# A change to a kernel

A Trainium2 kernel in raw Bass for eight cores. Each change is traced through the code before it is run; then its result is given, and at the end why.

## The inputs

From the reference program:

~~~python
D_MODEL = 1024
BATCH = 1
SEQ = 512
DEPTH = 2
Q_BLOCK = 128
SB_HEADS = 8
SB_HEAD_DIM = 64
MLA_HEADS = 8
MLA_NOPE_DIM = 64
MLA_ROPE_DIM = 32
MLA_V_DIM = 64
MLA_Q_RANK = 768
MLA_KV_RANK = 256
ROPE_THETA = 10000.0
CONV_WIDTH = D_MODEL
CONV_K = 3
D_FF = 2816
LN_EPS = 1e-5
RMS_EPS = 1e-6
DEEPNORM_ALPHA = (2 * DEPTH) ** 0.25
DEEPNORM_BETA = (8 * DEPTH) ** -0.25
N_EVEN = (DEPTH + 1) // 2
N_ODD = DEPTH // 2
SB_WIDTH = SB_HEADS * SB_HEAD_DIM
MLA_WIDTH = MLA_HEADS * MLA_V_DIM
MIX_IN_SPLITS = (SB_WIDTH, 2 * SB_WIDTH, 3 * SB_WIDTH,
                 3 * SB_WIDTH + MLA_Q_RANK, 3 * SB_WIDTH + MLA_Q_RANK + MLA_KV_RANK)
MIX_IN_WIDTH = 3 * SB_WIDTH + MLA_Q_RANK + MLA_KV_RANK + MLA_ROPE_DIM
kernel_name = "hybrid_stickbreak_mla_shortconv_macaron"
_drawn_inputs = setup_inputs
def setup_inputs(seed: int = 0) -> dict:
    key = jax.random.key(seed)
    ks = jax.random.split(key, 16)
    n = lambda k, shape: jax.random.normal(k, shape, jnp.float32)
    mix_out_in = SB_WIDTH + MLA_WIDTH
    return {
        "x": n(ks[0], (BATCH, SEQ, D_MODEL)),
        "ln_g": 1.0 + 0.02 * n(ks[1], (DEPTH, 3, D_MODEL)),
        "ln_b": 0.02 * n(ks[2], (DEPTH, 3, D_MODEL)),
        "ffn_w_gate": _dense(ks[3], (DEPTH, 2, D_MODEL, D_FF), D_MODEL),
        "ffn_w_up": _dense(ks[4], (DEPTH, 2, D_MODEL, D_FF), D_MODEL),
        "ffn_w_down": _dense(ks[5], (DEPTH, 2, D_FF, D_MODEL), D_FF, DEEPNORM_BETA),
        "mix_w_in": _dense(ks[6], (N_EVEN, D_MODEL, MIX_IN_WIDTH), D_MODEL),
        "mla_q_norm_g": 1.0 + 0.02 * n(ks[7], (N_EVEN, MLA_Q_RANK)),
        "mla_w_uq": _dense(ks[8], (N_EVEN, MLA_Q_RANK, MLA_HEADS * (MLA_NOPE_DIM + MLA_ROPE_DIM)), MLA_Q_RANK),
        "mla_kv_norm_g": 1.0 + 0.02 * n(ks[9], (N_EVEN, MLA_KV_RANK)),
        "mla_w_ukv": _dense(ks[10], (N_EVEN, MLA_KV_RANK, MLA_HEADS * (MLA_NOPE_DIM + MLA_V_DIM)), MLA_KV_RANK),
        "mix_w_out": _dense(ks[11], (N_EVEN, mix_out_in, D_MODEL), mix_out_in, DEEPNORM_BETA),
        "conv_w_in": _dense(ks[12], (N_ODD, D_MODEL, 3 * CONV_WIDTH), D_MODEL),
        "conv_w": _dense(ks[13], (N_ODD, CONV_K, CONV_WIDTH), CONV_K),
        "conv_w_out": _dense(ks[14], (N_ODD, CONV_WIDTH, D_MODEL), CONV_WIDTH, DEEPNORM_BETA),
    }
def setup_inputs(seed=0):
    import zlib
    import numpy as np
    out = dict(_drawn_inputs(seed))
    spreads = {}
    factors = {'mla_q_norm_g': 8.0, 'mla_kv_norm_g': 8.0}
    for name, (base, spread) in spreads.items():
        noise = np.random.default_rng([zlib.crc32(name.encode()), seed]).standard_normal(out[name].shape)
        drawn = base * np.exp(spread * noise) if base else spread * noise
        out[name] = __import__('jax').numpy.asarray(drawn.astype(out[name].dtype))
    for name, factor in factors.items():
        out[name] = (out[name] * factor).astype(out[name].dtype)
    return out
~~~

## The kernel

This version passes the check below. Parts that the changes do not touch are left out, as marked.

~~~python
from contextlib import ExitStack
import numpy as np
import concourse.bass as bass
from concourse import mybir
F32 = mybir.dt.float32
F32R = mybir.dt.float32r
ALU = mybir.AluOpType
ACT = mybir.ActivationFunctionType
AX = mybir.AxisListType
CORES = 8
P = 128
S = 512
D = 1024
F = 2816
KT = D // P
TT = S // P
FT = F // P
HALF = D // 2
OWN = S // CORES
# ... lines 20 to 24 left out
CHUNKS = F // CHUNK
ALPHA = 4.0 ** 0.25
OWN_STAGES = 5
GAIN_ROWS = 4 * OWN_STAGES
SPLIT_STAGE = 4
# ... lines 30 to 39 left out
KV_RANK = 256
KVK = KV_RANK // P
CKV = KV_RANK + ROPE
MLA_SCALE = float(MQ) ** -0.5
# ... lines 44 to 49 stand in the diff
U_GATE_UP, U_DOWN = 0, 2 * CHUNKS
U_CQ = 3 * CHUNKS
U_QSB = U_CQ + 4
U_CKV = U_QSB + 2
# ... lines 54 to 57 left out
U_OUT = U_VSB + 2
U_FFN2 = U_OUT + 4
U_FFN3 = U_FFN2 + 3 * CHUNKS
U_CONV = U_FFN3 + 3 * CHUNKS
U_COUT = U_CONV + 12
U_FFN4 = U_COUT + 4
# ... lines 64 to 111 left out
C_IDENT = 0
# ... lines 113 to 147 left out
def build_trunk(nc, x, stream, ln_first, ln_rows, q_norm_g, kv_norm_g, taps_in, consts, out):
    with ExitStack() as ctx:
        at = [16512]
        def place(name, shape, dt, offset=None):
            size = int(np.prod(shape[1:])) * 4
            if offset is None:
                offset = at[0]
                at[0] += size + -size % 32
            return nc.alloc_sbuf_tensor_at(name, shape, dt, offset=offset)
# ... lines 157 to 171 left out
        kvg = place("kvg", [P, KV_RANK], F32)
        taps = place("taps", [P, 3, KT], F32)
        gains = place("gains", [P, HALF], F32, cst_at + 4 * C_MIXER + 4 * UNIT)
        pick = place("pick", [P, 4, R], F32, cst_at + 4 * C_MIXER + 4 * UNIT + 2048)
# ... lines 176 to 182 stand in the diff
        half_neg = place("half_neg", [P, 1], F32)
        sq_sum = place("sq_sum", [P, 1 + TT], F32)
        mean_sq = place("mean_sq", [P, 1 + TT], F32)
        rms = place("rms", [P, 1 + TT], F32)
# ... lines 187 to 189 left out
        xT = place("xT", [P, TT, 2, KT, P], F32R)
        xn = place("xn", [P, TT, D], F32)
# ... lines 192 to 254 left out
        xo_own = place("xo_own", [P, KT, OWN], F32, left_at)
        mix_own = place("mix_own", [P, KT, OWN], F32, left_at + 4224)
        hT_own = [place(f"hT_own{n}", [P, 2, OWN], F32, left_at + 4224 + 512 * n) for n in range(2)]
# ... lines 258 to 260 left out
        ps = ctx.enter_context(nc.psum_tensor("ps", [P, 8, 512], F32))
        ps_flat = ps[:].rearrange("p b n -> p (b n)")
        ident = cst[:, C_IDENT:C_IDENT + P]
# ... lines 264 to 277 left out
        half_stats = sem("half_stats")
        stats_swapped = sem("stats_swapped")
        high_moved = sem("high_moved")
        out_stored = sem("out_stored")
# ... lines 282 to 285 left out
        unit_done = sem("unit_done")
        y_done = sem("y_done")
# ... lines 288 to 297 left out
        turned = sem("turned")
# ... lines 299 to 302 left out
        x_done = sem("x_done")
# ... lines 304 to 310 left out
        dve_step = sem("dve_step")
# ... lines 312 to 394 left out
        def blocks4(u):
            return raw[RAW_SLOT[u]][:].rearrange("p (b k n) -> p b k n", b=4, k=K4)
        def tile_of(u, f):
            return h[:, u + f, :] if u % 2 == 0 else h_up[:, f, :]
        def words(u, parts):
            return [w[:, 0:WIDTH[u]].rearrange("p (k n) -> p k n", k=parts) for w in split_places(u)]
        OWN_FFNS = (U_FFN2, U_FFN3, U_FFN4)
        Y_BANKS = {1: (2, 3), 2: (4, 5), 3: (4, 5), 4: (4, 4), 5: (4, 4)}
        GAIN_BANKS = {1: (0, 1, 4, 5), 2: (0, 1, 2, 3), 3: (0, 1, 2, 3), 4: (0, 1), 5: (0, 1)}
        TURN_BANK = 6
        SPARE_BANK = 7
        UKV_BANKS = (2, 3)
        KSB_BANKS, VSB_BANKS = (3, 7, 4, 5), (4, 5)
        MLA_S_BANKS, MLA_T_BANKS, MLA_PV_BANKS = (0, 1), (6, 7), (2, 3)
        SB_PV_BANKS = (0, 1)
        CONV_TURN_BANKS = ((3, 6), (7, 0))
        ROWS = {1: R, 2: R, 3: R, 4: OWN, 5: OWN}
        block = ctx.enter_context(nc.Block())
        @block.sync
        def _(sp):
            room = {U_OUT: done(U_UQ + 2), U_OUT + 1: (q_turned, 1), U_OUT + 3: (s_done, GROUP), U_FFN2: done(U_UKV), U_CQ + 3: (left_ready, 3), U_QSB: (left_ready, 7), U_CKV + 1: (left_ready, 11),
# ... lines 416 to 419 left out
            def load_unit(u):
                s = RAW_SLOT[u]
                before = [v for v in range(u) if RAW_SLOT[v] == s]
                if before:
                    v = before[-1]
                    sp.wait_ge(*(lo_done(v) if U_DOWN <= v < U_COUT and v not in GATE_UNITS else done(v)))
                elif s >= FREED0:
                    sp.wait_ge(*done(split_last((s - FREED0) // 2)))
                if u in room:
                    sp.wait_ge(*room[u])
                if u == UNITS - 1:
                    for cut, part in zip(FIRST_CUTS, last_in):
                        sp.dma_start(raw[s][:, cut], stream[u, :, cut]).then_inc(part, 16)
                else:
                    sp.dma_start(raw[s][:, 0:WIDTH[u]], stream[u, :, 0:WIDTH[u]]).then_inc(raw_full[s], 16)
            def load_x(t):
                sp.dma_start(xn[:, t, :], x[t * P:(t + 1) * P, :]).then_inc(x_in[t], 16)
            sp.dma_start(ident, consts[:, C_IDENT:C_IDENT + P]).then_inc(ident_in, 16)
            for half, (cut, part) in enumerate(zip(FIRST_CUTS, first_in)):
                for t in (2 * half, 2 * half + 1):
                    load_x(t)
                sp.dma_start(raw[0][:, cut], stream[0, :, cut]).then_inc(part, 16)
            load_unit(1)
            load_unit(2)
            sp.dma_start(cst[:, P:C_COLS], consts[:, P:C_COLS]).then_inc(consts_in, 16)
            sp.dma_start(taps[:], taps_in).then_inc(consts_in, 16)
            for u in range(SLOTS, UNITS):
                if u == U_DOWN + 2:
                    sp.wait_ge(product_done, products(U_DOWN - 1, D_P3))
                    for t in range(TT):
                        load_x(t)
                if u not in PRE_SPLIT:
# ... lines 452 to 462 stand in the diff
                pe.matmul(dst, left[0], right[0], start=first, stop=False, **more)
                pe.matmul(dst, left[0], right[1], start=False, stop=False, **more)
                return pe.matmul(dst, left[1], right[0], start=False, stop=last, **more)
            def own_product(bank, n, left, right, first, last):
                return product3(ps[0:R, bank, 0:n], left, right, first, last)
            def own_half(half, bank, n, left, right, first, last):
# ... lines 469 to 474 stand in the diff
            def wait_unit(u):
                pe.wait_ge(*lo_done(u))
            def turn_tile(m, t):
                for kt in range(KT):
                    mm = pe.transpose(ps[:, 2 * t + kt // 4, (kt % 4) * P:(kt % 4 + 1) * P],
                                      xn[:, t, kt * P:(kt + 1) * P], ident)
                    if kt % 4 == 3:
                        mm.then_inc(turned, 1)
            def place_gains(k):
                pe.wait_ge(pick_ready, k)
                if k < SPLIT_STAGE:
# ... lines 486 to 492 left out
            def turn_own(k):
# ... lines 494 to 500 left out
                pe.wait_ge(x_done, TT + 2 * (k - 1) + 1)
# ... lines 502 to 504 left out
                mm.then_inc(turned, 1)
            def turn_second(k):
                pe.wait_ge(x_done, TT + 2 * (k - 1) + 2)
# ... lines 508 to 510 left out
                mm.then_inc(turned, 1)
            def open_units(k, u0, bank):
# ... lines 513 to 527 left out
                for kt in range(2, 4):
                    if k > 1 and kt == 3:
                        wait_unit(u0)
                    mm = own_product(bank, UNIT // 4, xo_left(kt), (hi[:, kt, :], lo[:, kt, :]), False, False)
                mm.then_inc(unit_done, 1)
# ... lines 533 to 535 left out
                for kt in range(4, 8):
                    if kt == 6:
                        wait_unit(u0 + 1)
                    mm = own_product(bank, UNIT // 4, xo_left(kt), (hi[:, kt - 4, :], lo[:, kt - 4, :]), False, kt == KT - 1)
# ... lines 540 to 550 stand in the diff
                turn_tile(t, t)
            def block_product(dst, hi, lo, block, first, last):
                for q in range(K4):
                    mm = product3(dst, (hi[:, q, :], lo[:, q, :]), (xb_hi[block][:, q, :], xb_lo[block][:, q, :]),
                                  first and q == 0, last and q == K4 - 1, skip_group_check=True)
                return mm
            def plain_quarter(u, f, k):
                bank = (1, 5)[u] + 2 * f
                dst = ps[:, bank, k * TOK:(k + 1) * TOK]
# ... lines 560 to 587 left out
            plain_quarter(0, 1, 1).then_inc(unit_done, 1)
# ... lines 589 to 593 left out
            mm.then_inc(unit_done, 1)
            def product4(u):
# ... lines 596 to 598 left out
                block_product(ps[:, product_banks(u)[2], 0:TOK], left7_hi[u % 2][:, H_A22, :, :],
                              a_lo[u % SLOTS][:, A22, :, :], "T4", False, True).then_inc(unit_done, 1)
# ... lines 601 to 626 left out
            for u in range(U_DOWN, U_CQ - 2):
# ... lines 628 to 637 left out
                mm.then_inc(unit_done, 1)
# ... lines 639 to 645 left out
            def finish_tile(t):
                for half in range(2):
                    for u in (U_CQ - 2, U_CQ - 1) if t else (U_CQ - 1,):
                        for f in range(2):
                            mm = project_down(u, t, half, f, False, u == U_CQ - 1 and f == 1)
                        if u == U_CQ - 2 and (t, half) == (TT - 1, 1):
                            mm.then_inc(unit_done, 1)
                    mm.then_inc(y_done, 1)
            def turn_next(t):
                pe.wait_ge(x_done, t + 1)
# ... lines 656 to 664 left out
            def rank_units(u0, n_units, left, between=None):
                kts = 2 * n_units
                for u in range(u0, u0 + n_units):
# ... lines 668 to 674 left out
                    mm.then_inc(unit_done, 1)
                    if between and u == u0 + 1:
                        between()
            def wide_units(u0, bank, left, between=None):
                for u in (u0, u0 + 1):
# ... lines 680 to 686 left out
                    mm.then_inc(unit_done, 1)
# ... lines 688 to 882 left out
            def out_unit(n):
# ... lines 884 to 886 left out
                for half in range(2):
# ... lines 888 to 892 left out
                    if n == 3:
                        mm.then_inc(y_done, 1)
                if n < 3:
                    mm.then_inc(unit_done, 1)
# ... lines 897 to 924 left out
            def keep_clock(n):
                for _ in range(n):
                    pe.matmul(ps[:, SPARE_BANK, 0:P], ident, ident, start=True, stop=True)
            def own_ffn(k, base, nth):
# ... lines 929 to 932 left out
                def gate_up(u, i, k0):
# ... lines 934 to 939 left out
                    mm.then_inc(unit_done, 1)
# ... lines 941 to 946 left out
                def down(i):
                    u, last = d[i], i == CHUNKS - 1
# ... lines 949 to 951 left out
                    for half in range(2):
# ... lines 953 to 958 left out
                        if last:
                            mm.then_inc(y_done, 1)
                    if not last:
                        mm.then_inc(unit_done, 1)
# ... lines 963 to 971 left out
            def last_ffn():
                a, b, d = ffn_units(U_FFN4)
                def gate_up(u, i, k0):
# ... lines 975 to 980 left out
                    mm.then_inc(unit_done, 1)
                def turn_hidden(i):
                    pe.wait_ge(ho_done, 2 * CHUNKS + i + 1)
                    for f in range(2):
                        mm = pe.transpose(ps[:, 2 + i % 2, f * OWN:(f + 1) * OWN],
                                          h_nat[i % 2][0:OWN, f * P:(f + 1) * P], ident[0:OWN, 0:OWN])
                    mm.then_inc(ho_turned, 1)
                def down(i):
                    last = i == CHUNKS - 1
                    if last:
                        w = raw[RAW_SLOT[d[i]]][:].rearrange("p (k n) -> p k n", k=2)
                    else:
                        w = wait_raw(d[i], 2)
                    pe.wait_ge(hT_ready, 2 * CHUNKS + i + 1)
                    for f in range(2):
                        if i == CHUNKS - 2 and f == 1:
# ... lines 997 to 1007 stand in the diff
                        mm.then_inc(unit_done, 1)
                for i in range(CHUNKS + 1):
                    if i < CHUNKS:
# ... lines 1011 to 1022 left out
                        down(i - 1)
            turn_own(1)
            own_ffn(2, U_FFN2, 0)
            turn_own(2)
# ... lines 1027 to 1042 stand in the diff
                    mm = pe.matmul(ps[:, CONV_TURN_BANKS[j][0], m * R:(m + 1) * R], u_nat[0:R, m * P:(m + 1) * P],
                                   halo_first, start=True, stop=True)
                mm.then_inc(ub_turned, 1)
            def turn_gate(j):
                pe.wait_ge(b_copied, j + 1)
                for c in range(2):
                    mm = pe.transpose(ps[:, CONV_TURN_BANKS[j][1], c * P:(c + 1) * P], b_nat[:, c * P:(c + 1) * P], ident)
                mm.then_inc(ub_turned, 1)
            def gate_units(u0):
                for u in (u0, u0 + 1):
# ... lines 1053 to 1058 left out
                    mm.then_inc(unit_done, 1)
# ... lines 1060 to 1085 left out
        def _(act):
            steps = [0]
            def step(inst):
                inst.then_inc(act_step, 1)
                steps[0] += 1
            def split_hi(u):
# ... lines 1092 to 1099 left out
                act.activation(split_places(u)[0][:, 0:WIDTH[u]], raw[s][:, 0:WIDTH[u]],
                               ACT.Copy).then_inc(hi_done(u)[0], 1)
            def turn_hi(m, t):
                for half in range(2):
                    act.wait_ge(turned, 2 * m + half + 1)
                    act.activation(xT[:, t, 0, 4 * half:4 * half + 4, :],
                                   ps[:, 2 * t + half, :].rearrange("p (k n) -> p k n", k=4),
                                   ACT.Copy).then_inc(xT_hi_done, 1)
            def turn_own_hi(k):
                act.wait_ge(turned_quarter, k)
                act.activation(xo_hi[:, 0:2, :], ps[:, Y_BANKS[k][0], 0:2 * R].rearrange("p (k n) -> p k n", k=2),
                               ACT.Copy).then_inc(x_hi_quarter, 1)
                act.wait_ge(turned, 4 * TT + 2 * (k - 1) + 1)
                act.activation(xo_hi[:, 2:4, :], ps[:, TURN_BANK, 0:2 * R].rearrange("p (k n) -> p k n", k=2),
                               ACT.Copy).then_inc(xT_hi_done, 1)
                act.wait_ge(turned, 4 * TT + 2 * (k - 1) + 2)
                act.activation(xo_hi[:, 4:8, :], ps[:, TURN_BANK + 1, 0:4 * R].rearrange("p (k n) -> p k n", k=4),
                               ACT.Copy).then_inc(xT_hi_done, 1)
# ... lines 1118 to 1130 stand in the diff
                if j >= 2:
                    act.wait_ge(*done(U_DOWN + j - 2))
                act.activation(left_hi[j % 2][:], h[:, 2 * j:2 * j + 2, :], ACT.Copy).then_inc(left_hi_done, 1)
            def first_block_hi(t, half):
                block = ("B11", "B21", "B12", "B22")[2 * (t // 2) + half]
                cut = slice(t % 2 * P, (t % 2 + 1) * P)
                act.wait_ge(turned, 2 * t + half + 1)
                act.activation(xb_hi[block][:, :, cut], ps[:, 2 * t + half, :].rearrange("p (k n) -> p k n", k=K4),
                               ACT.Copy).then_inc(xb_hi_done, 1)
            def first_block_copy(t, half):
                act.wait_ge(xb_ready, 2 * t + half + 1)
                block = ("B11", "B21")[half] if t < 2 else "T3"
                act.activation(xb_full[block][:, :, t % 2 * P:(t % 2 + 1) * P],
                               ps[:, 2 * t + half, :].rearrange("p (k n) -> p k n", k=K4),
                               ACT.Copy).then_inc(xb_copied, 1)
            def blocks_hi(u, dst, src, signal):
                act.activation(left7_hi[u % 2][:, dst, :, :], blocks4(u)[:, src, :, :], ACT.Copy).then_inc(signal, 1)
# ... lines 1148 to 1169 left out
            for n, block in enumerate(("T1", "T3", "T2", "T4")):
                act.wait_ge(t_made, n + 1)
                act.activation(xb_hi[block][:], xb_full[block][:], ACT.Copy).then_inc(xb_hi_done, 1)
# ... lines 1173 to 1176 left out
            def rest_high(u):
# ... lines 1178 to 1180 left out
                act.activation(left7_hi[u % 2][:, H_S1:H_S4 + 1, :, :], sums[u % 2][:], ACT.Copy).then_inc(w_hi_done, 1)
            def keep_part(u, f, k, n):
                act.wait_ge(product_done, products(u, n))
                act.activation(tile_of(u, f)[:, k * TOK:(k + 1) * TOK], ps[:, product_banks(u)[0], 0:TOK],
                               ACT.Copy).then_inc(part_kept, 1)
# ... lines 1186 to 1213 left out
            act.activation(sum_rules[:], cst[:, C_MIXER:C_MIXER + 5 * P], ACT.Copy, scale=-1.0).then_inc(rules_ready, 1)
            act.activation(penalty_r[:], cst[:, C_PEN:C_PEN + TT * R].rearrange("p (t q) -> p t q", t=TT),
                           ACT.Copy).then_inc(rules_ready, 1)
            act.wait_ge(ident_in, 16)
            act.activation(ident_r[:], ident, ACT.Copy).then_inc(rules_ready, 1)
# ... lines 1219 to 1236 left out
            act.activation(qsb_nat[0:R, :], ps[0:R, 2, :], ACT.Copy, scale=HD ** -0.5).then_inc(qsb_copied, 1)
            split_hi(U_UQ)
            act.wait_ge(cq_turned, 1)
            act.activation(cqT_hi[:], ps[:, 3, 0:QK * R].rearrange("p (k n) -> p k n", k=QK),
                           ACT.Copy).then_inc(cqT_hi_done, 1)
# ... lines 1242 to 1250 left out
            act.activation(q_nat[0:R, :, 0:HD], ps[0:R, 0, :].rearrange("p (h n) -> p h n", h=HEADS),
                           ACT.Copy).then_inc(qn_copied, 1)
            split_hi(U_UKV)
            act.wait_ge(ckv_turned, 1)
            act.activation(ckvT_hi[:], ps[:, 4:4 + KVK, :], ACT.Copy).then_inc(ckvT_hi_done, 1)
            act.activation(kT_mla[HD:MQ, :, :], ps[HD:MQ, 6, :].unsqueeze(1).broadcast_to([ROPE, HEADS, S]),
                           ACT.Copy).then_inc(kr_placed, 1)
            def keys_copy(m):
                act.wait_ge(ksb_done, m + 1)
                act.activation(kT_sb[:, m, :], ps[:, KSB_BANKS[m], :], ACT.Copy).then_inc(ksb_act, 1)
            def latent_keys_copy(m):
                act.wait_ge(kn_done, m + 1)
                for a in range(2):
                    act.activation(kT_mla[0:HD, 2 * m + a, :], ps[HD * a:HD * a + HD, UKV_BANKS[m % 2], :],
                                   ACT.Copy).then_inc(kn_act, 1)
            def latent_values_copy(t):
                act.wait_ge(mv_done, t + 1)
                act.activation(v_mla[:, t, :], ps[:, UKV_BANKS[t % 2], :], ACT.Copy).then_inc(mv_act, 1)
# ... lines 1269 to 1358 left out
            def own_ffn(k, base, nth):
                a, b, d = ffn_units(base)
                rows_n = ROWS[k]
                def hidden_hi(i):
                    act.wait_ge(ho_turned, CHUNKS * nth + i + 1)
                    act.activation(hT_hi[i % 2][:], ps[:, 2 + i % 2, 0:2 * rows_n].rearrange("p (f q) -> p f q", f=2),
                                   ACT.Copy).then_inc(hT_hi_done, 1)
# ... lines 1366 to 1385 left out
            for j in range(2):
# ... lines 1387 to 1389 left out
                if j == 0:
                    act.wait_ge(x_lo_quarter, 3)
                    act.activation(xb_own[:, 0:2, :],
                                   ps[:, Y_BANKS[3][0], 0:2 * R].rearrange("p (k n) -> p k n", k=2)[:, :, 0:OWN],
                                   ACT.Copy).then_inc(xb_copied_own, 1)
                    act.wait_ge(xT_ready, 2 * TT + 2 * (SPLIT_STAGE - 2) + 1)
                    act.activation(xb_own[:, 2:4, :],
                                   ps[:, TURN_BANK, 0:2 * R].rearrange("p (k n) -> p k n", k=2)[:, :, 0:OWN],
                                   ACT.Copy).then_inc(xb_copied_own, 1)
                    act.wait_ge(xT_ready, 2 * TT + 2 * (SPLIT_STAGE - 2) + 2)
                    act.activation(xb_own[:, 4:8, :],
                                   ps[:, TURN_BANK + 1, 0:4 * R].rearrange("p (k n) -> p k n", k=4)[:, :, 0:OWN],
                                   ACT.Copy).then_inc(xb_copied_own, 1)
# ... lines 1403 to 1405 left out
                act.activation(c_nat[0:R, :], ps[0:R, 0, :], ACT.Copy).then_inc(c_copied, 1)
# ... lines 1407 to 1412 left out
                act.activation(b_nat[:], ps[:, 2, 0:GATE], ACT.Copy).then_inc(b_copied, 1)
# ... lines 1414 to 1416 left out
            for i in range(CHUNKS):
                b = ffn_units(U_FFN4)[1]
                act.wait_ge(*done(b[i]))
                act.activation(g_nat[OWN:P, :], ps[0:OWN, i % 2, 0:CHUNK], ACT.Silu).then_inc(g_done, 1)
            swap_stats(5)
        @block.vector
        def _(dve):
            steps = [0]
            def step(inst):
                inst.then_inc(dve_step, 1)
                steps[0] += 1
            def settle():
                dve.wait_ge(dve_step, steps[0])
            def split_lo(u):
                if u >= U_COUT or u in GATE_UNITS:
                    return
                dve.wait_ge(*hi_done(u))
                cut = slice(0, WIDTH[u])
                hi, lo = split_places(u)
                dve.tensor_tensor(lo[:, cut], raw[RAW_SLOT[u]][:, cut], hi[:, cut],
                                  ALU.subtract).then_inc(lo_done(u)[0], 1)
# ... lines 1438 to 1464 left out
            def halves():
                return [slice(half * HALF, (half + 1) * HALF) for half in range(2)]
            def norm_stats(n, rows_n, t, banks, scale, stage):
                rows_ = slice(0, rows_n)
                y0 = 2 * t if stage == 0 else 2 * TT + 2 * (stage - 1)
                for half, cut in enumerate(halves()):
                    y = ps[rows_, banks[half], :]
                    dve.wait_ge(y_done, y0 + half + 1)
                    step(dve.scalar_tensor_tensor(xn[rows_, t, cut], xn[rows_, t, cut], ALPHA / scale, y,
                                                  ALU.mult, ALU.add))
# ... lines 1475 to 1481 stand in the diff
            def close_own(k, scale):
                rows_ = slice(0, ROWS[k])
                norm_stats(TT + k - 1, ROWS[k], 0, Y_BANKS[k], scale, k)
                for half, cut in enumerate(halves()):
                    dve.wait_ge(gains_placed, 4 * (k - 1) + half + 1)
                    step(dve.scalar_tensor_tensor(xn[rows_, 0, cut], xn[rows_, 0, cut], mean_var[rows_, 0:1],
                                                  ps[rows_, GAIN_BANKS[k][2 * half], :], ALU.subtract, ALU.mult))
                settle()
                dve.wait_ge(rstd_ready, TT + k)
                for half, c0, c1, signal in ((0, 0, 2 * P, x_quarter), (0, 2 * P, HALF, x_done), (1, 0, HALF, x_done)):
                    dve.wait_ge(gains_placed, 4 * (k - 1) + 2 + half + 1)
                    x_part = xn[rows_, 0, half * HALF + c0:half * HALF + c1]
                    dve.scalar_tensor_tensor(x_part, x_part, rstd[rows_, :], ps[rows_, GAIN_BANKS[k][2 * half + 1], c0:c1],
                                             ALU.mult, ALU.add).then_inc(signal, 1)
# ... lines 1496 to 1508 stand in the diff
                settle()
                dve.tensor_scalar(veps[:], mean_var[:, 1:2], LN_EPS / scale ** 2, None, ALU.add).then_inc(var_ready, 1)
                dve.wait_ge(gains_placed, placed + 1)
                step(dve.scalar_tensor_tensor(xs, xs, mean_var[:, 0:1], ps[:, GAIN_BANKS[k][0], :], ALU.subtract,
                                              ALU.mult))
# ... lines 1514 to 1521 stand in the diff
                                  ALU.subtract).then_inc(left_ready, 1)
            def first_block_lo(t, half):
                block = ("B11", "B21", "B12", "B22")[2 * (t // 2) + half]
# ... lines 1525 to 1551 left out
            for t, cut in enumerate(halves_t):
                inst = dve.tensor_tensor(xb_full["T1"][:, :, cut], turned_block(2 + t, 0), xb_full["B11"][:, :, cut],
                                         ALU.subtract)
            inst.then_inc(t_made, 1)
            for t, cut in enumerate(halves_t):
                inst = dve.tensor_tensor(xb_full["T3"][:, :, cut], turned_block(2 + t, 1), xb_full["T3"][:, :, cut],
# ... lines 1558 to 1560 left out
            for t, cut in enumerate(halves_t):
                inst = dve.tensor_tensor(xb_full["T2"][:, :, cut], turned_block(2 + t, 1), xb_full["T1"][:, :, cut],
# ... lines 1563 to 1599 left out
            def corner11(u):
# ... lines 1601 to 1603 left out
                dve.tensor_tensor(c, c, product(u, 1), ALU.add).then_inc(corner_done, 1)
            def corner22(u):
                dve.wait_ge(part_kept, kept_parts(u, K_U4))
                dve.tensor_tensor(corner(u, 1, 1), corner(u, 0, 1), product(u, 2), ALU.add).then_inc(corner_done, 1)
            def corner12(u):
                dve.wait_ge(product_done, products(u, D_P3))
                c = corner(u, 0, 1)
                dve.tensor_tensor(c, c, product(u, 3), ALU.add).then_inc(corner_done, 1)
            def corner21(u):
                dve.wait_ge(*done(u))
                c = corner(u, 1, 0)
                dve.tensor_tensor(c, c, product(u, 2), ALU.add).then_inc(corner_done, 1)
            def gate_times_up(i, f):
                dve.wait_ge(silu_done, i + 1)
                dve.wait_ge(corner_done, corners(2 * i + 1, C_21))
                dve.tensor_tensor(h[:, 2 * i + f, :], h[:, 2 * i + f, :], h_up[:, f, :], ALU.mult).then_inc(h_done, 1)
# ... lines 1620 to 1625 left out
            dve.tensor_tensor(h[:, 0:2, :], h[:, 0:2, :], ps[:, 5:8:2, :], ALU.mult).then_inc(h_done, 2)
# ... lines 1627 to 1688 left out
            def root_mean(col, n_cols, width, scale):
                rows_ = slice(0, R if col == 0 else P)
# ... lines 1691 to 1714 left out
            def rotate(x1, x2, cos, sin, out1, out2, scratch, ready):
# ... lines 1716 to 1723 left out
                dve.tensor_tensor(out2, c, d, ALU.add).then_inc(ready, 1)
# ... lines 1725 to 1732 left out
            for t in range(TT):
                dve.scalar_tensor_tensor(ckv_nat[:, t, 0:KV_RANK], ps[:, 4 + t, 0:KV_RANK], rms[:, 1 + t:2 + t],
                                         kvg[:], ALU.mult, ALU.mult).then_inc(ckv_ready, 1)
# ... lines 1736 to 1761 left out
            def stick(g):
                z = ps[:, 4 * g:4 * g + 4, 0:GW]
                dve.wait_ge(log_ready, g + 1)
                dve.scalar_tensor_tensor(sticks[g][:], z, 0.0, sticks[g][:], ALU.max, ALU.add).then_inc(stick_ready, 1)
# ... lines 1766 to 1794 left out
            def mla_norm(n):
# ... lines 1796 to 1799 left out
                dve.tensor_scalar(p, p, p_sum[0:R, n:n + 1], None, ALU.mult).then_inc(p_ready, 1)
# ... lines 1801 to 1832 left out
            stick_low(0)
            values_copy(3)
            split_lo(U_OUT + 1)
            stick(1)
# ... lines 1837 to 1845 stand in the diff
                rows_n = ROWS[k]
                def hidden_lo(i):
                    dve.wait_ge(hT_hi_done, CHUNKS * nth + i + 1)
                    dve.tensor_tensor(hT_lo[i % 2][:], ps[:, 2 + i % 2, 0:2 * rows_n].rearrange("p (f q) -> p f q", f=2),
                                      hT_hi[i % 2][:], ALU.subtract).then_inc(hT_ready, 1)
                for i in range(CHUNKS):
                    if i >= 1:
                        hidden_lo(i - 1)
                    split_lo(a[i] + SLOTS)
                    dve.wait_ge(g_done, CHUNKS * nth + i + 1)
                    dve.tensor_tensor(h_nat[i % 2][0:rows_n, :], g_nat[0:rows_n, :],
                                      ps[0:rows_n, i % 2, CHUNK:2 * CHUNK], ALU.mult).then_inc(ho_done, 1)
# ... lines 1858 to 1868 left out
            def last_ffn():
# ... lines 1870 to 1873 left out
                for i in range(CHUNKS):
# ... lines 1875 to 1877 left out
                    dve.tensor_tensor(h_nat[i % 2][0:OWN, :], g_nat[OWN:P, :], ps[OWN:P, i % 2, 0:CHUNK],
                                      ALU.mult).then_inc(ho_done, 1)
# ... lines 1880 to 1889 left out
            def conv_half(j):
# ... lines 1891 to 1907 left out
                dve.tensor_tensor(mix_own[:, GROUP * j:GROUP * (j + 1), :].rearrange("p (h c) q -> p h c q", h=2),
                                  conv_acc[:].rearrange("p (h c) q -> p h c q", h=2), gate,
                                  ALU.mult).then_inc(mix_ready, 1)
            for j in range(2):
# ... lines 1912 to 1919 left out
                dve.tensor_tensor(u_nat[0:R, :], c_nat[0:R, :], ps[0:R, 1, :], ALU.mult).then_inc(u_done, 1)
# ... lines 1921 to 1929 left out
        def _(pool):
# ... lines 1931 to 1935 left out
            def pick_rows(k):
                if k > 1:
                    pool.wait_ge(gains_placed, 4 * (k - 1) if k <= SPLIT_STAGE else 4 * (SPLIT_STAGE - 1) + 2)
                if k < SPLIT_STAGE:
                    inst = pool.tensor_copy(pick[:], ident[:, 4 * (k - 1):4 * k].unsqueeze(2).broadcast_to([P, 4, R]))
                else:
                    rows_ = ident[0:GAIN_ROWS, 4 * (k - 1):4 * k]
# ... lines 1943 to 1945 left out
            def root(n, rows_n):
                pool.wait_ge(var_ready, n + 1)
                if n >= 1:
                    pool.wait_ge(x_done, n if n <= TT else TT + 2 * (n - TT))
# ... lines 1950 to 1955 left out
            for n, (rows_n, cols) in enumerate(((R, slice(0, 1)), (P, slice(1, 1 + TT)))):
                pool.wait_ge(mean_ready, n + 1)
                for c in range(cols.start, cols.stop):
                    inst = pool.tensor_tensor(rms[0:rows_n, c:c + 1], mean_sq[0:rows_n, c:c + 1], half_neg[0:rows_n, :],
                                              ALU.pow)
                inst.then_inc(rms_ready, 1)
                if n == 0:
                    pool.wait_ge(turned, 4 * TT)
# ... lines 1964 to 1972 left out
    place = core * OWN + np.concatenate([np.arange(OWN), np.arange(-HALO, 0), np.arange(OWN, S - HALO)])
    return place % S
def shape_constants(core):
    token, query = tokens(core), core * OWN + np.concatenate([np.arange(OWN), np.arange(-HALO, 0)])
    c = np.zeros((P, C_COLS), np.float32)
    row, col = np.arange(P)[:, None], np.arange(P)[None, :]
# ... lines 1979 to 1995 left out
def weight_stream(w):
# ... lines 1997 to 2004 left out
    def put_blocks(u, m):
        for b in range(4):
            block = m[HALF * (b % 2):HALF * (b % 2 + 1), P * (b // 2):P * (b // 2 + 1)]
            stream[u, :, b * HALF:(b + 1) * HALF] = block.reshape(K4, P, P).transpose(1, 0, 2).reshape(P, -1)
    for i in range(CHUNKS):
        cut = slice(i * CHUNK, (i + 1) * CHUNK)
        put_blocks(U_GATE_UP + 2 * i, gate[0, 0][:, cut])
        put_blocks(U_GATE_UP + 2 * i + 1, up[0, 0][:, cut])
        put(U_DOWN + i, down[0, 0][cut])
    for base, layer, n in ((U_FFN2, 0, 1), (U_FFN3, 1, 0), (U_FFN4, 1, 1)):
        a, b, d = ffn_units(base)
# ... lines 2016 to 2021 stand in the diff
    mix = w["mix_w_in"][0]
    put_all(U_QSB, mix[:, 0:SB_W], D // 2)
    put_all(U_KSB, mix[:, SB_W:2 * SB_W], D // 2)
    put_all(U_VSB, mix[:, 2 * SB_W:3 * SB_W], D // 2)
    put_all(U_CQ, mix[:, 3 * SB_W:3 * SB_W + Q_RANK], 2 * P)
    put_all(U_CKV, mix[:, 3 * SB_W + Q_RANK:], D // 2)
    uq = w["mla_w_uq"][0].reshape(Q_RANK, HEADS, MQ)
    uq = np.concatenate([uq[:, :, 0:HD].reshape(Q_RANK, -1), uq[:, :, HD:].reshape(Q_RANK, -1)], axis=1)
    put_all(U_UQ, uq, 2 * P)
    ukv = w["mla_w_ukv"][0].reshape(KV_RANK, HEADS, 2 * HD)
# ... lines 2032 to 2045 left out
def kernel(**inputs):
# ... lines 2047 to 2059 left out
    for core in range(CORES):
        own = {"x_tokens": np.ascontiguousarray(x[tokens(core)]),
# ... lines 2062 to 2070 left out
~~~

## The check

Each version is built for the chip and then run in the instruction-level simulator with its race detector on. The run must end, and the outputs must be finite and agree with the reference within bounds. A version can fail by a data race, a semaphore race, a deadlock, NaN or inf, wrong values, a read of memory that it has not written, or a refusal by the build. The simulator fills memory that was never written with NaN and refuses most reads of bytes that still belong to an earlier tile.

## Change 1, to the kernel above

~~~diff
--- before.py
+++ after.py
@@ -44,6 +44,7 @@
 GROUP = HEADS // 2
 GW = GROUP * R
 GATE = SB_W // 2
+PARTS = (slice(0, 2 * P), slice(2 * P, HALF))
 PAIR = 2
 PW = PAIR * R
 MASKED = -1e30
@@ -176,7 +177,7 @@
         pick_split = place("pick_split", [GAIN_ROWS, 2, P], F32, cst_at + 4 * C_MIXER + 4 * UNIT + 2048)
         gb_at = at[0]
         gb = place("gb", [P, 2, D], F32)
-        stats = place("stats", [P, 2, 6], F32)
+        stats = place("stats", [P, 4, 6], F32)
         mean_var = place("mean_var", [P, 2], F32)
         veps = place("veps", [P, 1], F32)
         rstd = place("rstd", [P, 1], F32)
@@ -452,11 +453,12 @@
                     load_unit(u)
                 if u in LOAD_EARLY:
                     load_unit(LOAD_EARLY[u])
-            sp.wait_ge(x_done, TT + 2 * OWN_STAGES)
-            for half in range(2):
-                sp.dma_start(out[:, half * HALF:(half + 1) * HALF],
-                             xn[half * OWN:(half + 1) * OWN, 0, 0:HALF]).then_inc(out_stored, 16)
-            sp.wait_ge(out_stored, 32)
+            for n, cut in enumerate(PARTS):
+                sp.wait_ge(x_done, TT + 2 * (OWN_STAGES - 1) + n + 1)
+                for half in range(2):
+                    sp.dma_start(out[:, half * HALF + cut.start:half * HALF + cut.stop],
+                                 xn[half * OWN:(half + 1) * OWN, 0, cut]).then_inc(out_stored, 16)
+            sp.wait_ge(out_stored, 64)
         @block.tensor
         def _(pe):
             def product3(dst, left, right, first, last, **more):
@@ -469,6 +471,17 @@
                 rows_h = slice(half * OWN, (half + 1) * OWN)
                 return pe.matmul(ps[rows_h, bank, 0:n], left, right, start=first, stop=last,
                                  tile_position=(0, half * OWN), skip_group_check=True)
+            def own_part(half, bank, cut, left, right, first, last):
+                rows_h = slice(half * OWN, (half + 1) * OWN)
+                return pe.matmul(ps[rows_h, bank, cut], left, right, start=first, stop=last,
+                                 tile_position=(0, half * OWN), skip_group_check=True)
+            def close_parts(bank, lefts, rights):
+                for cut in PARTS:
+                    for n, (left, right) in enumerate(zip(lefts, rights)):
+                        for half in range(2):
+                            mm = own_part(half, bank, cut, left, right[:, half * HALF + cut.start:half * HALF + cut.stop],
+                                          False, n == len(lefts) - 1)
+                    mm.then_inc(y_done, 1)
             def wait_raw(u, parts):
                 pe.wait_ge(raw_full[RAW_SLOT[u]], 16 * RAW_FILL[u])
                 return raw[RAW_SLOT[u]][:].rearrange("p (k n) -> p k n", k=parts)
@@ -540,11 +553,13 @@
                 mm.then_inc(unit_done, 1)
             def turn_split(k):
                 place_gains(k)
-                keep_clock(13)
-                pe.wait_ge(x_done, TT + 2 * k)
-                for kt in range(KT // 2):
-                    mm = pe.transpose(ps[:, TURN_BANK, kt * P:(kt + 1) * P], xn[:, 0, kt * P:(kt + 1) * P], ident)
-                mm.then_inc(turned, 2)
+                keep_clock(4)
+                for n in range(2):
+                    pe.wait_ge(x_done, TT + 2 * (k - 1) + n + 1)
+                    for c in range(2):
+                        col = (2 * n + c) * P
+                        mm = pe.transpose(ps[:, TURN_BANK + n, c * P:(c + 1) * P], xn[:, 0, col:col + P], ident)
+                    mm.then_inc(turned, 1)
             pe.wait_ge(ident_in, 16)
             def turn_first(t):
                 pe.wait_ge(x_in[t], 16)
@@ -997,11 +1012,12 @@
                             turn_hidden(CHUNKS - 1)
                         if last:
                             pe.wait_ge(last_in[f], 16)
+                        if last and f == 1:
+                            close_parts(Y_BANKS[5][0], [hT_own[i % 2][:, f, :]], [w[:, f, :]])
+                            break
                         for half in range(2):
                             mm = own_half(half, Y_BANKS[5][half], HALF, hT_own[i % 2][:, f, :],
-                                          w[:, f, half * HALF:(half + 1) * HALF], i == 0 and f == 0, last and f == 1)
-                            if last and f == 1:
-                                mm.then_inc(y_done, 1)
+                                          w[:, f, half * HALF:(half + 1) * HALF], i == 0 and f == 0, False)
                     if last:
                         place_gains(5)
                     else:
@@ -1027,16 +1043,16 @@
             own_ffn(3, U_FFN3, 1)
             turn_own(3)
             def conv_out(u):
-                w, last = wait_raw(u, 2), u == U_FFN4 - 1
+                w = wait_raw(u, 2)
+                if u == U_FFN4 - 1:
+                    close_parts(Y_BANKS[4][0], [mix_own[:, KT - 2 + k, :] for k in range(2)], [w[:, k, :] for k in range(2)])
+                    return
                 for k in range(2):
                     kt = 2 * (u - U_COUT) + k
                     for half in range(2):
                         mm = own_half(half, Y_BANKS[4][half], HALF, mix_own[:, kt, :],
-                                      w[:, k, half * HALF:(half + 1) * HALF], kt == 0, kt == KT - 1)
-                        if kt == KT - 1:
-                            mm.then_inc(y_done, 1)
-                if not last:
-                    mm.then_inc(unit_done, 1)
+                                      w[:, k, half * HALF:(half + 1) * HALF], kt == 0, False)
+                mm.then_inc(unit_done, 1)
             def turn_u(j):
                 pe.wait_ge(u_done, j + 1)
                 for m in range(GROUP):
@@ -1118,13 +1134,13 @@
             def move_high():
                 act.activation(xn[OWN:P, 0, 0:HALF], xn[0:OWN, 0, HALF:D], ACT.Copy).then_inc(high_moved, 1)
             def swap_stats(k):
-                act.wait_ge(half_stats, k - SPLIT_STAGE + 1)
-                act.activation(stats[OWN:P, 1, :], stats[0:OWN, 0, :], ACT.Copy).then_inc(stats_swapped, 1)
+                act.wait_ge(half_stats, 2 * (k - SPLIT_STAGE) + 2)
+                act.activation(stats[OWN:P, 2:4, :], stats[0:OWN, 0:2, :], ACT.Copy).then_inc(stats_swapped, 1)
             def turn_split_copy(k):
-                act.wait_ge(turned, 4 * TT + 2 * k)
-                for half in range(2):
-                    act.activation(xo_own[:, 4 * half:4 * half + 4, :],
-                                   ps[:, TURN_BANK, :].rearrange("p (k h n) -> p h k n", k=4, h=2)[:, half, :, :],
+                for n in range(2):
+                    act.wait_ge(turned, 4 * TT + 2 * (k - 1) + n + 1)
+                    act.activation(xo_own[:, 4 * n:4 * n + 4, :],
+                                   ps[:, TURN_BANK + n, 0:2 * P].rearrange("p (k n) -> p k n", k=4),
                                    ACT.Copy).then_inc(xT_ready, 1)
             def left_high(j):
                 act.wait_ge(h_done, FT if j == 1 else 2 * j + 2)
@@ -1475,7 +1491,7 @@
                     settle()
                     step(dve.bn_stats(stats[rows_, half, :], xn[rows_, t, cut]))
                 settle()
-                step(dve.bn_aggr(mean_var[rows_, :], stats[rows_, :, :].rearrange("p a b -> p (a b)")))
+                step(dve.bn_aggr(mean_var[rows_, :], stats[rows_, 0:2, :].rearrange("p a b -> p (a b)")))
                 settle()
                 dve.tensor_scalar(veps[rows_, :], mean_var[rows_, 1:2], LN_EPS / scale ** 2, None,
                                   ALU.add).then_inc(var_ready, 1)
@@ -1496,13 +1512,15 @@
             def close_split(k, scale):
                 xs = xn[:, 0, 0:HALF]
                 placed = 4 * (SPLIT_STAGE - 1) + 2 * (k - SPLIT_STAGE)
-                dve.wait_ge(y_done, 2 * TT + 2 * k)
                 dve.wait_ge(high_moved, 1)
-                step(dve.scalar_tensor_tensor(xs, xs, ALPHA / scale, ps[:, Y_BANKS[k][0], :], ALU.mult, ALU.add))
-                settle()
-                dve.bn_stats(stats[:, 0, :], xs).then_inc(half_stats, 1)
-                dve.wait_ge(half_stats, k - SPLIT_STAGE + 1)
-                step(dve.tensor_copy(stats[0:OWN, 1, :], stats[OWN:P, 0, :]))
+                for n, cut in enumerate(PARTS):
+                    dve.wait_ge(y_done, 2 * TT + 2 * (k - 1) + n + 1)
+                    step(dve.scalar_tensor_tensor(xs[:, cut], xs[:, cut], ALPHA / scale, ps[:, Y_BANKS[k][0], cut],
+                                                  ALU.mult, ALU.add))
+                    settle()
+                    dve.bn_stats(stats[:, n, :], xs[:, cut]).then_inc(half_stats, 1)
+                dve.wait_ge(half_stats, 2 * (k - SPLIT_STAGE) + 2)
+                step(dve.tensor_copy(stats[0:OWN, 2:4, :], stats[OWN:P, 0:2, :]))
                 settle()
                 dve.wait_ge(stats_swapped, k - SPLIT_STAGE + 1)
                 step(dve.bn_aggr(mean_var[:], stats[:].rearrange("p a b -> p (a b)")))
@@ -1514,8 +1532,9 @@
                 settle()
                 dve.wait_ge(rstd_ready, TT + k)
                 dve.wait_ge(gains_placed, placed + 2)
-                dve.scalar_tensor_tensor(xs, xs, rstd[:], ps[:, GAIN_BANKS[k][1], :], ALU.mult,
-                                         ALU.add).then_inc(x_done, 2)
+                for cut in PARTS:
+                    dve.scalar_tensor_tensor(xs[:, cut], xs[:, cut], rstd[:], ps[:, GAIN_BANKS[k][1], cut], ALU.mult,
+                                             ALU.add).then_inc(x_done, 1)
             def left_low(j):
                 dve.wait_ge(left_hi_done, j + 1)
                 dve.tensor_tensor(left_lo[j % 2][:], h[:, 2 * j:2 * j + 2, :], left_hi[j % 2][:],
@@ -1837,9 +1856,9 @@
             stick_low(1)
             split_lo(U_OUT + 2)
             split_lo(U_OUT + 3)
-            split_lo(U_FFN2)
             sb_mix_low(0)
             sb_mix_low(1)
+            split_lo(U_FFN2)
             close_own(1, 1.0)
             def own_ffn(k, base, nth):
                 a, b, d = ffn_units(base)
@@ -2016,6 +2035,8 @@
         for i in range(CHUNKS):
             cut = slice(i * CHUNK, (i + 1) * CHUNK)
             both = np.concatenate([gate[layer, n][:, cut], up[layer, n][:, cut]], axis=1)
+            if base == U_FFN4:
+                both = both.reshape(2, 2, 2, P, -1).transpose(1, 2, 0, 3, 4).reshape(D, -1)
             put(a[i], both[0:D // 2])
             put(b[i], both[D // 2:])
             put(d[i], down[layer, n][cut])
~~~

### Trace

1. Hunks in order.
- `PARTS`: column cuts 0:256 and 256:512.
- `stats` grows to [P, 4, 6].
- The SP tail becomes four stores, with waits on `x_done` and `out_stored` 64.
- New PE helpers `own_part` and `close_parts` work on one Y bank and increment `y_done` per cut.
- `turn_split` transposes into banks 6 and 7 with one `turned` increment each.
- `last_ffn.down` and `conv_out` close through `close_parts`.
- `swap_stats` moves two stat groups, and `turn_split_copy` reads banks 6 and 7.
- `norm_stats` restricts `bn_aggr` to `stats[rows_, 0:2, :]`.
- `close_split` adds, collects statistics and closes per cut.
- `split_lo(U_FFN2)` moves behind `sb_mix_low`.
- FFN4 rows of gate and up are permuted.

2. Allocation. One `stats` row goes from 48 to 96 bytes, so the padded size goes from 64 to 96. Growth is 32 bytes. The full total depends on omitted lines, so no sum is formed.

3. Output stores. At k=5, `x_done` stands at TT + 8 = 12 before the stage. DVE raises it to 13 after columns 0:256 and 14 after 256:512. SP waits for exactly 13, then 14. With n=0, half=0, `out[:, 0:256]` takes `xn[0:64, 0, 0:256]`; half=1 gives `out[:, 512:768]` from rows 64:128. With n=1 the ranges are 256:512 and 768:1024. The output is covered once. Four stores add 64, and `sp.wait_ge(out_stored, 64)` waits for all of them. The DVE write that may still run covers 256:512 while the first stores read 0:256, so the ranges are disjoint.

4. Transposes and weight order. `x_done` at k=4 is 11, then 12. For n=0, chunks 0 and 1 go to bank 6; for n=1, chunks 2 and 3 go to bank 7. Each transpose of 128 rows has 64 columns of low-half tokens and 64 of high-half tokens. The ACT view `(k n)` with k=4 gives tiles 0, 4, 1, 5, then 2, 6, 3, 7. The weight code reshapes to (half, n, c) and transposes to (n, c, half), which also gives 0, 4, 1, 5, 2, 6, 3, 7. `put(a[i], both[0:D // 2])` takes the first four and `b[i]` the others. Orders agree.

5. Does the split turn collide in a bank? ACT waits for `turned` 16+6+1=23 and reads bank 6, while PE may write bank 7. It then waits for 24 and reads bank 7. Those are different banks. `keep_clock(4)` also writes bank 7, but it precedes the transposes on PE, and the Trainium skill's TensorE page states that matmuls start and complete in program order. Whether a later `keep_clock` in `last_ffn` touches bank 7 lies in omitted lines, so nothing is claimed there. The two single increments of `turned` and `xT_ready` keep the old totals of two.

6. Statistics. At k=4, two `bn_stats` raise `half_stats` to 1 and 2; ACT and DVE both wait for 2. At k=5 they wait for 4. DVE copies `stats[OWN:P, 0:2]` to rows 0:64 of groups 2:4, and ACT copies the opposite direction. The aggregate reads all four groups after `settle()` and `stats_swapped`. Each group covers 256 elements, so the weights are equal. Before stage 5 overwrites groups 0:1, DVE has already waited for stage 4's `stats_swapped`, which covers ACT's read. ACT's stage 5 write to groups 2:3 waits for `half_stats` 4, after the settled stage 4 `bn_aggr`. No statistic is read unwritten. `norm_stats` feeds only its two written groups.

7. Moved `split_lo(U_FFN2)`. It waits for `hi_done(U_FFN2)` and writes the lo copy. It now comes after both `sb_mix_low` calls. Could those calls need U_FFN2's low part? Their bodies are omitted; by name they serve the mixer output, which precedes `own_ffn(2, U_FFN2, 0)`. No printed line closes a cycle.

8. Accumulation in the closing matmuls. `conv_out` has units 0 to 2 with kt 0 to 5; the last unit uses `mix_own[:, KT - 2 + k, :]`, kt 6 and 7, with `w[:, k, :]`. Every closing matmul has `start=False`, so it adds to columns whose bits were set by the kt=0 group. The last unit still leaves `unit_done` untouched, as the removed `if not last` did. In `down`, f=0 is added in full and f=1 by cuts; `break` leaves only the f loop and `place_gains(5)` still follows. Sums are complete.

9. Who may touch the Y bank between the two `y_done` increments? `Y_BANKS` is `4: (4, 4), 5: (4, 4)`, so both halves and both cuts lie in bank 4: half 0 on partitions 0:64, half 1 on 64:128. For k=4, `close_parts` issues four matmuls into `ps[rows_h, 4, 0:256]`, and the last executes `mm.then_inc(y_done, 1)`, raising it to 15. PE then issues four more matmuls into `ps[rows_h, 4, 256:512]` with no wait in between, and only then raises it to 16.

10. DVE's first trip has `dve.wait_ge(y_done, 2 * TT + 2 * (k - 1) + n + 1)`, which is 15. It then runs `scalar_tensor_tensor` with `ps[:, Y_BANKS[k][0], cut]`, reading all 128 partitions of bank 4, columns 0:256. PE's writes to columns 256:512 of the same bank and the same four quadrants are ordered against this read by nothing. The removed line `dve.wait_ge(y_done, 2 * TT + 2 * k)` waited for 16 and kept them apart.

11. Do disjoint columns save it? The bytes do not overlap. But the Trainium skill's PSUM page says any two engines on one bank and 32-partition quadrant at once raise a collision error, a TensorE write against a VectorE read included, also at disjoint columns; the guard must be by bank, not address. Could another wait delay DVE? `dve.wait_ge(high_moved, 1)` concerns the copy of `xn` by ACT, and is already met at k=5. It names no PE matmul of the second cut.

12. The same holds for k=5: `y_done` 17 releases DVE while two matmuls into bank 4, columns 256:512 are still to run. The second trip waits for 18, after the last write, and is sound. `place_gains(5)` then writes banks 0 and 1, not bank 4.

13. Is the timing realistic? DVE needs only the semaphore before its read, and PE goes straight on with four 256-column fp32 matmuls at k=4. An overlap is likely, and no edge excludes it. The turn got separate banks 6 and 7; the Y halves did not.

14. Weighing. Counts, permutation, statistics and stores close. The remaining fault is the unordered PE write and DVE read of bank 4, met first in stage 4 after `conv_out(U_FFN4 - 1)`. The values themselves would be right, so the forecast rests on the bank conflict being checked for disjoint columns. The forecast is a data race in the form of a PSUM bank conflict.

Verdict before the run: it fails with a data race (chance of passing: 27 in 100).

### Result

The version failed with a data race.

~~~text
PsumBankConflict: PSUM bank conflict (core 0): DVE READ(ps) and the earlier PE WRITE(ps) both use PSUM bank 4, partitions 0-31, and nothing orders them: the earlier instruction is PE instruction #4193 and engine DVE is only synchronized with PE instructions through #4190.
Prior Instruction I-5178 :  PE Matmult out=[dt.float32@ps_set+2304:[[4096, 64], [1, 256]]] in=[dt.float32@raw_more5_185_set+1280:[[2048, 128], [1, 256]], dt.float32@mix_own_172_set+448:[[512, 128], [1, 64]]] start_tensor_calc=False stop_tensor_calc=True tile_size=(128, 64) tile_position=(0, 0) 
Current Instruction I-7765 : DVE TensorScalarPtr wait:S[y_done]>=15 out=[dt.float32@xn_86_set:[[4096, 128], [1, 256]]] in=[dt.float32@xn_86_set:[[4096, 128], [1, 256]], 1.4142135623730951, dt.float32@ps_set+2048:[[4096, 128], [1, 256]]] op0=AluOpType.mult reverse0=False op1=AluOpType.add reverse1=False apply_transpose=False is_tensor_scalar_addr=False is_scalar_tensor_tensor=True is_tensor_tensor_scan=False negate_second_output=False  update:S[dve_step]++1
~~~

## Trying a fix

Steps 9 to 11 found it: `y_done` 15 synchronizes DVE through PE #4190, while #4193 writes `ps_set+2304`, bank 4, second cut, `mix_own` kt 7, half 0. Each cut needs its own bank; bank 5 has no printed use in these stages. Stage 5, step 12, needs it too.

~~~diff
--- before.py
+++ after.py
@@ -401,5 +401,5 @@
             return [w[:, 0:WIDTH[u]].rearrange("p (k n) -> p k n", k=parts) for w in split_places(u)]
         OWN_FFNS = (U_FFN2, U_FFN3, U_FFN4)
-        Y_BANKS = {1: (2, 3), 2: (4, 5), 3: (4, 5), 4: (4, 4), 5: (4, 4)}
+        Y_BANKS = {1: (2, 3), 2: (4, 5), 3: (4, 5), 4: (4, 5), 5: (4, 5)}
         GAIN_BANKS = {1: (0, 1, 4, 5), 2: (0, 1, 2, 3), 3: (0, 1, 2, 3), 4: (0, 1), 5: (0, 1)}
         TURN_BANK = 6
@@ -476,6 +476,6 @@
                 return pe.matmul(ps[rows_h, bank, cut], left, right, start=first, stop=last,
                                  tile_position=(0, half * OWN), skip_group_check=True)
-            def close_parts(bank, lefts, rights):
-                for cut in PARTS:
+            def close_parts(banks, lefts, rights):
+                for bank, cut in zip(banks, PARTS):
                     for n, (left, right) in enumerate(zip(lefts, rights)):
                         for half in range(2):
@@ -1014,9 +1014,11 @@
                             pe.wait_ge(last_in[f], 16)
                         if last and f == 1:
-                            close_parts(Y_BANKS[5][0], [hT_own[i % 2][:, f, :]], [w[:, f, :]])
+                            close_parts(Y_BANKS[5], [hT_own[i % 2][:, f, :]], [w[:, f, :]])
                             break
                         for half in range(2):
-                            mm = own_half(half, Y_BANKS[5][half], HALF, hT_own[i % 2][:, f, :],
-                                          w[:, f, half * HALF:(half + 1) * HALF], i == 0 and f == 0, False)
+                            for bank, cut in zip(Y_BANKS[5], PARTS):
+                                mm = own_part(half, bank, cut, hT_own[i % 2][:, f, :],
+                                              w[:, f, half * HALF + cut.start:half * HALF + cut.stop],
+                                              i == 0 and f == 0, False)
                     if last:
                         place_gains(5)
@@ -1046,11 +1048,12 @@
                 w = wait_raw(u, 2)
                 if u == U_FFN4 - 1:
-                    close_parts(Y_BANKS[4][0], [mix_own[:, KT - 2 + k, :] for k in range(2)], [w[:, k, :] for k in range(2)])
+                    close_parts(Y_BANKS[4], [mix_own[:, KT - 2 + k, :] for k in range(2)], [w[:, k, :] for k in range(2)])
                     return
                 for k in range(2):
                     kt = 2 * (u - U_COUT) + k
                     for half in range(2):
-                        mm = own_half(half, Y_BANKS[4][half], HALF, mix_own[:, kt, :],
-                                      w[:, k, half * HALF:(half + 1) * HALF], kt == 0, False)
+                        for bank, cut in zip(Y_BANKS[4], PARTS):
+                            mm = own_part(half, bank, cut, mix_own[:, kt, :],
+                                          w[:, k, half * HALF + cut.start:half * HALF + cut.stop], kt == 0, False)
                 mm.then_inc(unit_done, 1)
             def turn_u(j):
@@ -1516,5 +1519,5 @@
                 for n, cut in enumerate(PARTS):
                     dve.wait_ge(y_done, 2 * TT + 2 * (k - 1) + n + 1)
-                    step(dve.scalar_tensor_tensor(xs[:, cut], xs[:, cut], ALPHA / scale, ps[:, Y_BANKS[k][0], cut],
+                    step(dve.scalar_tensor_tensor(xs[:, cut], xs[:, cut], ALPHA / scale, ps[:, Y_BANKS[k][n], cut],
                                                   ALU.mult, ALU.add))
                     settle()
~~~

DVE now reads bank 4 while PE closes bank 5, and waits for the second `y_done` before reading bank 5. Every accumulated product goes to its cut's bank, with `start=True` at the first term there; semaphore totals and SBUF space stay unchanged. Stage 3's reads of bank 5 precede `x_done`. The remaining risks are a left-out use of bank 5, and left-out `keep_clock` calls on bank 7 while ACT reads the split turn. Chance of passing: 80 in 100.

The patched version passed the check.

The run confirms that no bank conflict is left in stage 4 or 5 (no chip run). The patch cures the fault and keeps the overlap in both stages; stage 5's part was not tested alone. "Each cut needs its own bank" is too strong: waiting for both `y_done` increments would also order the pair, without the overlap. That left-out lines leave bank 5 free was a guess, and the left-out `keep_clock` calls on bank 7 could not be read; the check found no conflict in either bank.

## Why change 1 failed

The rule that decides the case is in the Trainium skill's PSUM page: two engines on one bank and quadrant need ordering, even at disjoint columns. Before the change, the one printed read of bank 4 by DVE in stage 4 waited for `y_done` 2 * 4 + 2 * 4 = 16, raised after the last write. By that page a chip is harmed too when the accesses overlap: error 1004 and mostly wrong reads (not run).

The trace in hindsight. The forecast was right, by the true cause; steps 9 to 11 decided it. The result settles step 14's doubt whether disjoint columns are checked.

Step 14's "The values themselves would be right" is false of a chip: the same PSUM page says that colliding reads mostly return wrong data. What the simulator would have read without its check is not shown. Step 4 misnames the halves: its "low-half tokens" and "high-half tokens" are the same 64 tokens, since `move_high` copies columns 512:1024 of rows 0:64 into rows 64:128, so the halves are of the model columns; the tile order it derives is right.

Step 12's second fault is real by the same rule, but the failing run stopped in stage 4 and did not show it. The patched version does not have it: in stage 5 too the second cut is written to bank 5 while DVE reads bank 4.

Step 7 leaned on the names of left-out bodies; step 12's banks for `place_gains(5)` rest on `GAIN_BANKS` alone. Step 13's "An overlap is likely" is a guess.

To carry over. When one wait on a matmul result is split into column parts so that a reader starts earlier, check that the parts still being written lie in another PSUM bank, or at least in other quadrants; disjoint columns of one bank are not enough.
